# A change to a kernel

A Trainium2 kernel in Tile for eight cores. Each change is traced through the code before it is run; then its result is given, and at the end why.

## The inputs

From the reference program:

~~~python
D_MODEL = 1024
BATCH = 1
SEQ = 256
DEPTH = 2
HEAD_DIM = 64
ROT_DIM = HEAD_DIM // 4
ROPE_THETA = 500000.0
NORM_EPS = 1e-6
Q_BLOCK = 128
D_FF = 2816
SB_HEADS = 4
NSA_HEADS = 8
NSA_GROUPS = 2
NSA_HPG = NSA_HEADS // NSA_GROUPS
NSA_CMP_LEN = 32
NSA_CMP_STRIDE = 16
NSA_CMP_HIDDEN = 2 * HEAD_DIM
NSA_SEL_LEN = 64
NSA_SEL_N = 16
NSA_WINDOW = 512
NSA_FORCED_SCORE = 1.0e4
DSA_HEADS = 4
DSA_IDX_HEADS = 8
DSA_IDX_DIM = 32
DSA_IDX_ROT = DSA_IDX_DIM // 4
DSA_TOPK = 256
SB_W = SB_HEADS * HEAD_DIM
NSA_QW = NSA_HEADS * HEAD_DIM
NSA_KVW = NSA_GROUPS * HEAD_DIM
DSA_QW = DSA_HEADS * HEAD_DIM
IN_WIDTHS = (SB_W, SB_W, SB_W,
             NSA_QW, NSA_KVW, NSA_KVW, NSA_KVW, NSA_KVW, NSA_KVW, NSA_KVW, 3 * NSA_HEADS,
             DSA_QW, HEAD_DIM, HEAD_DIM, DSA_IDX_HEADS * DSA_IDX_DIM, DSA_IDX_DIM, DSA_IDX_HEADS)
D_IN = sum(IN_WIDTHS)
kernel_name = "hybrid_sb_nsa_dsa_macaron"
_drawn_inputs = setup_float32
def setup_float32(seed: int = 0) -> dict:
    key = jax.random.key(0)
    ks = jax.random.split(key, 21)
    f32 = jnp.float32
    def normal(k, shape, scale):
        return jax.random.normal(k, shape, f32) * scale
    def gain(k, shape):
        return 1.0 + 0.02 * jax.random.normal(k, shape, f32)
    D, L = D_MODEL, DEPTH
    cmp_in = NSA_CMP_LEN * HEAD_DIM
    return {
        "x": jax.random.normal(ks[0], (BATCH, SEQ, D), f32),
        "ffn1_norm": gain(ks[1], (L, D)),
        "ffn1_w_gu": normal(ks[2], (L, D, 2 * D_FF), D ** -0.5),
        "ffn1_w_down": normal(ks[3], (L, D_FF, D), D_FF ** -0.5),
        "mix_norm": gain(ks[4], (L, D)),
        "w_in": normal(ks[5], (L, D, D_IN), D ** -0.5),
        "w_gate": normal(ks[6], (L, D, 3 * D), D ** -0.5),
        "nsa_q_norm": gain(ks[7], (L, HEAD_DIM)),
        "nsa_k_norm": gain(ks[8], (L, 3, HEAD_DIM)),
        "nsa_cmp_pe": normal(ks[9], (L, 2, NSA_CMP_LEN, HEAD_DIM), 0.1),
        "nsa_cmp_w1": normal(ks[10], (L, 2, cmp_in, NSA_CMP_HIDDEN), cmp_in ** -0.5),
        "nsa_cmp_w2": normal(ks[11], (L, 2, NSA_CMP_HIDDEN, HEAD_DIM), NSA_CMP_HIDDEN ** -0.5),
        "dsa_q_norm": gain(ks[12], (L, HEAD_DIM)),
        "dsa_k_norm": gain(ks[13], (L, HEAD_DIM)),
        "w_br_a": normal(ks[14], (L, SB_W, D), SB_W ** -0.5),
        "w_br_b": normal(ks[15], (L, NSA_QW, D), NSA_QW ** -0.5),
        "w_br_c": normal(ks[16], (L, DSA_QW, D), DSA_QW ** -0.5),
        "w_out": normal(ks[17], (L, D, D), D ** -0.5),
        "ffn2_norm": gain(ks[18], (L, D)),
        "ffn2_w_gu": normal(ks[19], (L, D, 2 * D_FF), D ** -0.5),
        "ffn2_w_down": normal(ks[20], (L, D_FF, D), D_FF ** -0.5),
    }
def setup_float32(seed=0):
    import zlib
    import numpy as np
    out = dict(_drawn_inputs(seed))
    spreads = {}
    factors = {'ffn1_norm': 3.049,
     'nsa_q_norm': 8.0,
     'nsa_k_norm': 8.0,
     'dsa_q_norm': 8.0,
     'dsa_k_norm': 8.0,
     'ffn2_norm': 4.399}
    for name, (base, spread) in spreads.items():
        noise = np.random.default_rng([zlib.crc32(name.encode()), seed]).standard_normal(out[name].shape)
        drawn = base * np.exp(spread * noise) if base else spread * noise
        out[name] = jnp.asarray(drawn.astype(out[name].dtype))
    for name, factor in factors.items():
        out[name] = (out[name] * factor).astype(out[name].dtype)
    return out
def setup_inputs():
    return {k: jnp.asarray(v).astype(jnp.bfloat16) for k, v in setup_float32(0).items()}
~~~

## The kernel

This version passes the check below. Parts that the changes do not touch are left out, as marked.

~~~python
import contextlib
import numpy as np
import concourse.bass as bass
from concourse import mybir
F32 = mybir.dt.float32
F16 = mybir.dt.float16
BF16 = mybir.dt.bfloat16
AF = mybir.ActivationFunctionType
OP = mybir.AluOpType
AX = mybir.AxisListType
A8 = ("core_a", "core_b", "hbm")
G8 = [list(range(8))]
# ... lines 13 to 19 left out
HS = [slice(0, 128), slice(128, 256)]
# ... lines 21 to 35 left out
def _consts():
# ... lines 37 to 40 left out
    def unit(kind):
        C = np.ones((64, 256)); S = np.zeros((64, 256)); R = np.zeros((64, 64))
        A = np.zeros((64, 64)); B = np.ones(64)
# ... lines 44 to 70 left out
    for c in range(8):
        for ti, (k0, k1) in enumerate(((kC, kB), (kE, kF))):
            for h, kk in enumerate((k0[c], k1[c])):
                C, S, R, A, B = unit(kk)
# ... lines 75 to 99 left out
    cc, sc = _rope(16 * np.arange(16) + 31, 16)
# ... lines 101 to 122 left out
def _body(tc, ins, outs):
    nc = tc.nc
    V, S, P, T, Q = nc.vector, nc.scalar, nc.gpsimd, nc.tensor, nc.sync
    K = {k: nc.inline_tensor(v, name="cst_" + k) for k, v in _consts().items()}
    SPLIT_MIX = [2, 1]
    IDX = [True, True]
    SPLIT_F = {(0, 0): 2, (0, 1): 1, (1, 0): 1, (1, 1): 1}
    with tc.sbuf_pool(name="w", bufs=1) as wp, tc.sbuf_pool(name="a1", bufs=1) as ap1, \
# ... lines 131 to 133 left out
        def ps_s(shape, dt=F32, name="ps_s"):
            return pss.tile(shape, dt, name=name, tag="s")
        def ps_t(shape, dt=F32, name="ps_t"):
            return pst.tile(shape, dt, name=name, tag="t")
        def ps_o(shape, dt=F32, name="ps_o"):
            return pso.tile(shape, dt, name=name, tag="o")
        hist = []
        def load(out, in_, gate=None, depth=None, eng=Q):
            d = eng.dma_start(out=out, in_=in_)
            if gate is not None:
                tc.add_manual_dep(d.ins, gate.ins.name, SYNC, reason="load after gate")
# ... lines 145 to 220 left out
        win, wgt, wbr, wout, cw1 = {}, {}, {}, {}, {}
# ... lines 222 to 242 left out
        def load_cw1(l, parts=(0, 1), **kw):
            c1 = cw1.get(l)
            if c1 is None:
# ... lines 246 to 249 left out
        def load_br(l, **kw):
            w = wp.tile([128, 8, 128], BF16, name=f"wbr{l}")
# ... lines 252 to 256 left out
            wbr[l] = w
# ... lines 258 to 277 left out
        onet = ap1.tile([128, 1], F32, name="onet")
        V.memset(onet[:], 1.0)
# ... lines 280 to 284 left out
        for i in range(2):
            t_ = ap1.tile([128, 256], F32, name=f"ssr{i}")
            P.memset(t_[:], 0.0)
            ssr2.append(t_)
        QE = ap1.tile([128, 8, 32], F16, name="QE")
        QL = ap1.tile([128, 8, 32], F16, name="QL")
        QF = ap1.tile([128, 8, 32], F16, name="QF")
        QD = ap1.tile([128, 8, 32], F16, name="QD")
        QDl = ap1.tile([128, 8, 32], F16, name="QDl")
        for q_ in (QE, QL, QF, QD, QDl):
            P.memset(q_[:], 0.0)
        s16 = ap1.tile([128, 16], F16, name="s16")
        P.memset(s16[:], 0.0)
        vcz = ap1.tile([128, 2, 64], F16, name="vcz")
        P.memset(vcz[:], 0.0)
        pcat = ap1.tile([128, 128], F16, name="pcat")
        P.memset(pcat[:], 0.0)
        cbuf = ap1.tile([128, 257], F32, name="cbuf")
        P.memset(cbuf[:], 0.0)
        zb = ap1.tile([128, 256], BF16, name="zb")
        V.memset(zb[:], 0.0)
        def warm(n):
            if n:
                p_ = ps_t([128, 256])
                for _ in range(n):
                    T.matmul(p_[:], zb[:, 0:128], zb[:], start=True, stop=True)
        warm(14)
# ... lines 312 to 315 left out
        hx = [ap2.tile([128, 8, 256], F16, name="hx0", tag="gx"), ap1.tile([128, 8, 256], F16, name="hx1", tag="VT")]
        sqj = ap1.tile([128, 1024], BF16, name="sqj", tag="gO")
# ... lines 318 to 321 left out
        def squares_x(t):
            S.activation(sqj[:], xtm[:, t], AF.Square, accum_out=ssx[:, t:t + 1])
            V.tensor_scalar(dgx[:, t], identb[:], ssx[:, t:t + 1], None, OP.mult)
        def flip(t):
            px = [ps_s([128, 4, 128], BF16), ps_t([128, 4, 128], BF16)]
# ... lines 327 to 330 left out
        def prep(t, ks=range(8)):
            for k in ks:
                S.activation(hx[0][:, k, HS[t]], xT[t][:, k], AF.Copy, scale=g0[:, k:k + 1])
                V.scalar_tensor_tensor(
                    hx[1][:, k, HS[t]], xT[t][:, k], g0[:, k:k + 1], hx[0][:, k, HS[t]], OP.mult, OP.subtract)
# ... lines 336 to 343 left out
        def rstd_half(rstd, pm, h):
            lnm = ap2.tile([128, 128], F32, name="lnh", tag="lnh")
            S.activation(lnm[:], pm[:], AF.Ln, bias=epst[:, 0:1])
            S.activation(rstd[:, HS[h]], lnm[:], AF.Exp, scale=-0.5)
        def make_rstd(pm):
            rstd = ap2.tile([128, 256], F32, name="rstd", tag="rstd")
            lnm = ap1.tile([128, 256], F32, name="lnm", tag="lnm")
            S.activation(lnm[:], pm[:], AF.Ln, bias=epst[:, 0:1])
            S.activation(rstd[:], lnm[:], AF.Exp, scale=-0.5)
            return rstd
# ... lines 354 to 358 left out
        def setup_own():
# ... lines 360 to 362 left out
            V.tensor_scalar(goh[:], go[:], 0.5, None, OP.mult)
# ... lines 364 to 372 left out
        def pre_gain(gi, h, x):
            P.tensor_scalar(state["xog"][:, HS[h]], x[:, HS[h]], go[:, gi:gi + 1], None, OP.mult)
        def setup_norms():
# ... lines 376 to 381 left out
            V.tensor_tensor(G[:], SELt, nT[:].unsqueeze(1).to_broadcast([128, 4, 13]), OP.mult)
# ... lines 383 to 387 left out
        def make_Cg(l):
            Cg = ap1.tile([128, 2, 256], F32, name="Cg", tag="Cg")
            for t in range(2):
                P.tensor_scalar(Cg[:, t], CSt[:, 0, t], gcol[:, 2 * l + t:2 * l + t + 1], None, OP.mult)
            return Cg
        pets = {}
        def make_pet(l):
            pet = ap2.tile([64, 32], BF16, name="pet", tag="pet")
            pp = ps_t([64, 32], BF16)
            T.transpose(pp[:], peT[:, l], identb[0:32, 0:32])
            V.tensor_copy(pet[:], pp[:])
            pets[l] = pet
        def gate_up(l, f, t, h, gx, ns, lead=None):
            w = wgu[l, f]
            o, n = TS[t]
            if (l, f, t) == (0, 0, 0):
                p_ = [ps_s([128, 128]), ps_o([128, 128])]
                order = [(4 * kh + k, s, g) for kh in range(2) for s in range(ns) for g in range(2) for k in range(4)]
            else:
                pgt_ = ps_s([128, 2, 128])
                p_ = [pgt_[:, 0], pgt_[:, 1]]
                order = [(k, s, g) for g in range(2) for s in range(ns) for k in range(8)]
            for k, s, g in order:
                T.matmul(p_[g][0:n], w[:, k, g, t:256:2] if t < 2 else w[:, k, g, 256:352], gx[s][:, k, HS[h]],
                         start=(k == 0 and s == 0), stop=(k == 7 and s == ns - 1))
            return p_
        def lead_in(l, f, gx, get_pm):
            rstd = ap2.tile([128, 256], F32, name="rstd", tag="rstd")
            rstd_half(rstd, get_pm(0), 0)
            return gate_up(l, f, 0, 0, gx, 1), rstd
        def ffn(cc, sems, hid, l, f, gx, ns, get_pm, lead, hooks=None):
            hooks = hooks or {}
            hown = ap2.tile([128, 3, 256], F16, name="hown", tag="hown")
            first = (l, f) == (0, 0)
            rstd = None
            if not first:
                lead, rstd = lead
            scaled = rstd is not None
            if not scaled:
                rstd = ap2.tile([128, 256], F32, name="rstd", tag="rstd")
            pieces = [(h, t) for h in range(2) for t in range(3)]
            live = {}
            def s1(i):
                h, t = pieces[i]
                n = TS[t][1]
                pgu = lead if i == 0 else gate_up(l, f, t, h, gx, ns)
                if i == 0 and first:
                    flip(1)
                if i == 0 and not scaled:
                    rstd_half(rstd, get_pm(0), 0)
                gs = ap2.tile([128, 128], F32, name="gs", tag="gs")
                V.tensor_tensor(gs[0:n], pgu[0][0:n], rstd[0:n, HS[h]], OP.mult)
                V.tensor_scalar(gs[0:n], gs[0:n], -40.0, None, OP.max)
                sil = ap2.tile([128, 128], F32, name="sil", tag="sil")
                S.activation(sil[0:n], gs[0:n], AF.Exp, scale=-1.0)
                us = ap2.tile([128, 128], F32, name="us", tag="us")
                V.tensor_tensor(us[0:n], pgu[1][0:n], rstd[0:n, HS[h]], OP.mult)
                P.tensor_tensor(us[0:n], us[0:n], gs[0:n], OP.mult)
                live[i] = (n, sil, us)
                if i == 1:
                    live["pm"] = get_pm(1)
            def s2(i):
                n, sil, us = live[i]
                S.activation(sil[0:n], sil[0:n], AF.Ln, bias=onet[0:n, 0:1])
                if i == 1:
                    lnb = ap2.tile([128, 128], F32, name="lnh", tag="lnh")
                    S.activation(lnb[:], live.pop("pm")[:], AF.Ln, bias=epst[:, 0:1])
                S.activation(sil[0:n], sil[0:n], AF.Exp, scale=-1.0)
                if i == 1:
                    S.activation(rstd[:, HS[1]], lnb[:], AF.Exp, scale=-0.5)
            def s3(i):
                h, t = pieces[i]
                n, sil, us = live.pop(i)
                return V.tensor_tensor(hown[0:n, t, HS[h]], sil[0:n], us[0:n], OP.mult)
            def exchange(ids):
                sem = next(sems)
                inc = 0
                parts = [hid[0:TS[pieces[i][1]][1], pieces[i][1], :, HS[pieces[i][0]]] for i in ids]
                for part, i in zip(parts, ids):
# ... lines 467 to 470 left out
                    inc += cc.remote_dma_broadcast_einops(part, hown[0:TS[t][1], t, HS[h]], remote_sem=sem,
                                                          repeat="R p f -> S p R f")
# ... lines 473 to 476 left out
                cc.wait_inc(sem, inc, acquire=parts)
# ... lines 478 to 487 left out
            pd = [ps_o([128, 128]), ps_o([128, 128])]
            def down(h, t):
                n = TS[t][1]
                for r in range(8):
                    T.matmul(pd[h][:], wd[0:n, r, t], hid[0:n, t, r, HS[h]], start=(t == 0 and r == 0),
# ... lines 493 to 498 left out
            return pd, rest, lambda: down(1, 2)
        def gather_x(scale, gi, ns, gnext):
            g = (goh if scale == 0.5 else go)[:, gi:gi + 1]
            own = ap2.tile([128, 2, 256], F16, name="own", tag="own")
            gx = [(ap2, ap1)[s].tile([128, 8, 256], F16, name=f"gx{s}", tag=("gx", "gxl")[s]) for s in range(ns)]
# ... lines 504 to 508 left out
            def half(cc, sems, h, pd, fill=None, loads=None, early=None, idle=0, late=False):
                hs = HS[h]
                sem0, sem1 = next(sems), next(sems)
                if h == 0:
                    prev.append(state["xo"])
                    state["xo"] = ap2.tile([128, 256], F32, name="xn", tag="xo")
                xo, xn = prev[0], state["xo"]
                V.scalar_tensor_tensor(own[:, 0, hs], pd[:], g, state["xog"][:, hs], OP.mult, OP.add)
                i1 = cc.remote_dma_broadcast_einops(gx[0][:, :, hs], own[:, 0, hs], remote_sem=sem0,
                                                    repeat="R p f -> S p R f")
                e_ = V.scalar_tensor_tensor(xn[:, hs], pd[:], float(scale), xo[:, hs], OP.mult, OP.add)
                if early is not None:
                    early(e_)
                S.activation(sq[:, hs], xn[:, hs], AF.Square)
                i2 = 0
                if ns == 2:
                    V.scalar_tensor_tensor(own[:, 1, hs], xn[:, hs], go[:, gi:gi + 1], own[:, 0, hs],
                                           OP.mult, OP.subtract)
                    i2 += cc.remote_dma_broadcast_einops(gx[1][:, :, hs], own[:, 1, hs], remote_sem=sem1,
                                                         repeat="R p f -> S p R f")
                got = fill() if fill is not None and not late else None
                pss_ = ps_t([1, 128])
                T.matmul(pss_[:], oneb[:], sq[:, hs], start=True, stop=True)
                warm(idle)
                c = S.copy(sso[:, hs], pss_[:])
                i2 += cc.remote_dma_broadcast_einops(ssr[0:8, hs], sso[:, hs], remote_sem=sem1,
                                                     repeat="R p f -> S (R p) f")
                if loads is not None:
                    loads(c)
                cc.wait_inc(sem0, i1, acquire=[gx[0][:, :, hs]])
                got = fill() if late else got
                cc.wait_inc(sem1, i2, acquire=[ssr[0:8, hs]] + [gx_[:, :, hs] for gx_ in gx[1:]])
                if gnext is not None:
                    pre_gain(gnext, h, xn)
                return got
            outs_ = [gx_[:] for gx_ in gx] + [ssr[0:8]]
            def get_pm(h):
                pm = ps_t([128, 128])
                T.matmul(pm[:], onesf[0:8], ssr[0:8, HS[h]], start=True, stop=True)
                return pm
            return gx, ssr, get_pm, half, outs_
        def project(l, t, s, h, gx, ns, pz):
            if t < 2:
                if s == 0:
                    pz[t, h] = (ps_o, ps_s)[t]([128, 128])
                dst = pz[t, h][:]
            else:
                if s == 0 and h == 0:
                    pz[t] = ps_s([128, 256])
                dst = pz[t][:, HS[h]]
            for k in range(8):
                T.matmul(dst, win[l][:, k, t], gx[s][:, k, HS[h]], start=(k == 0 and s == 0),
                         stop=(k == 7 and s == ns - 1))
        def mixer(l, gx, ns, ssr, get_pm, Cg, pz, load_kv, load_at, load_cm, after_a, after_o, load_gm):
            KV = ap1.tile([128, 8, 256], F16, name="KV", tag="KV")
            VT = ap1.tile([64, 8, 256], F16, name="VT", tag="VT")
            own = ap2.tile([128, 3, 256], F16, name="ownkv", tag="ownkv")
            olo = ap1.tile([128, 2, 256], F16, name="olo", tag="olo")
            def squares(t, h):
# ... lines 568 to 571 left out
                S.activation(zg[:], z[:], AF.Copy, scale=gcol[:, 2 * l + t:2 * l + t + 1])
                return sq, zg
            def rotate(t, h, sq, zg):
                pa = ps_t([128, 128])
                T.matmul(pa[:], RBt[:, 2 + t], sq[:], start=True, stop=False)
                T.matmul(pa[:], BMt[:, t], ssr[:, HS[h]], start=False, stop=True)
                pr = (ps_o, ps_t)[t]([128, 128])
# ... lines 579 to 582 left out
            cc = blk.enter_context(tc.collective(
                replica_groups=G8, sems=7,
                shared_outs=[KV[:], VT[:], QE[0:64], QL[0:64], QF[64:128], QD[64:128], QDl[64:128], cmpg[:]]))
            send = cc.remote_dma_broadcast_einops
            rstd = ap2.tile([128, 256], F32, name="rstd", tag="rstd")
            def a2a(dst, src, sem):
                return send(dst, src, remote_sem=cc.sems[sem], rearrange="R p (S t) -> S p R t",
                            sizes=dict(t=32))
            def turned(t, h, sq, zg):
# ... lines 592 to 611 left out
                if t == 0:
                    if h == 0:
                        load_kv(klast)
                    i0 = send(KV[:, :, hs], own[:, 0, hs], remote_sem=cc.sems[(0, 5)[h]], repeat="R p f -> S p R f")
                    cc.wait_inc(cc.sems[(0, 5)[h]], i0, acquire=[KV[:, :, hs]])
# ... lines 617 to 623 left out
            if ns == 2:
                project(l, 2, 1, 0, gx, ns, pz)
            turned(1, 0, *sk[1])
            for s in range(ns):
                project(l, 0, s, 1, gx, ns, pz)
            sk = [squares(0, 1)]
            for s in range(ns):
                project(l, 1, s, 1, gx, ns, pz)
            sk.append(squares(1, 1))
            turned(0, 1, *sk[0])
            project(l, 2, 0, 1, gx, ns, pz)
            turned(1, 1, *sk[1])
            if ns == 2:
                project(l, 2, 1, 1, gx, ns, pz)
            for h in range(2):
                rstd_half(rstd, get_pm(h), h)
            ph = ps_o([128, 16])
# ... lines 641 to 649 left out
            def own_hz():
                V.tensor_copy(cb[:], ph[:, 15:16])
                V.tensor_scalar(hz[:], ph[:, 0:15], cb[:, 0:1], -80.0, OP.add, OP.max)
            def own_out():
                V.tensor_tensor(s16[:, 0:15], he[:], hz[:], OP.mult)
# ... lines 655 to 657 left out
            def own_send(pc):
                c = S.copy(cown[:], pc[:])
                i6 = send(cmpg[:], cown[:], remote_sem=cc.sems[6], repeat="R p f -> S (R p) f")
                load_cm(c)
                cc.wait_inc(cc.sems[6], i6, acquire=[cmpg[:]])
                blk.close()
            own_mlp()
            warm((0, 6)[l])
# ... lines 666 to 668 left out
            V.tensor_tensor(own[:, 2], pz[2][:], rstd[:], OP.mult)
            i4 = a2a(QD[64:128], own[64:128, 2], 4)
            if IDX[l]:
                t32c = ap1.tile([128, 256], F32, name="t32c", tag="t32")
                V.tensor_tensor(t32c[64:128], pz[2][64:128], rstd[64:128], OP.mult)
# ... lines 674 to 677 left out
            i3 = send(VT[:], own[0:64, 2], remote_sem=cc.sems[3], repeat="R p f -> S p R f")
            load_at(m)
            cc.wait_inc(cc.sems[1], i1, acquire=[QE[0:64]] + ([QL[0:64]] if IDX[l] else []))
            pq = [ps_s([128, 2, 128]), ps_t([128, 2, 128])]
# ... lines 682 to 687 left out
            warm(3)
            QI = ap1.tile([128, 4, 128], F16, name="QI", tag="QI")
            S.copy(QI[:, 0:nh], pq[0][:, 0:nh])
            S.activation(he[:], hz[:], AF.Exp, scale=-1.0)
            V.tensor_copy(QI[:, 2:2 + nh], pq[1][:, 0:nh])
            cc.wait_inc(cc.sems[2], i2, acquire=[QF[64:128]])
            cc.wait_inc(cc.sems[4], i4, acquire=[QD[64:128]] + ([QDl[64:128]] if IDX[l] else []))
            cc.wait_inc(cc.sems[3], i3, acquire=[VT[:]])
            iwl = ap1.tile([128, 2, 4, 32], F16, name="iwl", tag="iwl")
            pw = ps_t([128, 2])
            for h, qd in enumerate((QD, QDl)[0:nh]):
                V.tensor_tensor(iwl[:, h], qd[:, 5].unsqueeze(1).to_broadcast([128, 4, 32]),
                                h16[:, 132:136].unsqueeze(2).to_broadcast([128, 4, 32]), OP.mult)
            sgl = ap1.tile([128, 32], F32, name="sgl", tag="sgl")
            P.tensor_scalar(sgl[:], QD[:, 4], -40.0, None, OP.max)
            pL = [ps_s([128, 256]), ps_s([128, 256])]
# ... lines 704 to 711 left out
            V.tensor_scalar(selw[:, 0], selT, iw[:, 0:1], None, OP.mult)
            rl = ap1.tile([128, 2, 256], F32, name="rl", tag="rl")
            S.activation(he[:], he[:], AF.Ln, bias=onet[:, 0:1])
            S.activation(rl[:, 0], pL[0][:], AF.Relu)
            S.activation(rl[:, 1], pL[1][:], AF.Relu)
            S.activation(selw[:, 1], selT, AF.Copy, scale=iw[:, 1:2])
            S.activation(he[:], he[:], AF.Exp, scale=-1.0)
            psc = ps_o([128, 256])
            T.matmul(psc[:], identb[:], causal, start=True, stop=False)
            pz_ = ps_s([128, 256])
# ... lines 722 to 728 left out
            def topk(*fns):
                r = tk["r"]
                m8 = ap2.tile([128, 8], F32, name="m8", tag="m8")
                V.max(m8[:], tk["cur"][:])
                if fns:
                    fns[0]()
                V.match_replace(sc[r % 2][:], m8[:], tk["cur"][:], -3e38)
                for f in fns[1:]:
                    f()
                tk["cur"] = sc[r % 2]
                tk["r"] = r + 1
            qg = (QE[:, 0:4].rearrange("p r t -> p (r t)"), QF[:, 0:4].rearrange("p r t -> p (r t)"))
            def scores(g):
                psg = ps_s([128, 2, 256])
# ... lines 743 to 746 left out
            S.activation(sgl[:], sgl[:], AF.Exp, scale=-1.0)
            S.activation(sgl[:], sgl[:], AF.Ln, bias=onet[:, 0:1])
            S.activation(sgl[:], sgl[:], AF.Exp, scale=-1.0)
            gl = ap1.tile([128, 4, 32], F16, name="gl", tag="gl")
            P.tensor_tensor(gl[:], sgl[:].unsqueeze(1).to_broadcast([128, 4, 32]),
                            h16[:, 128:132].unsqueeze(2).to_broadcast([128, 4, 32]), OP.mult)
            na = ap1.tile([128, 256], F32, name="na", tag="na")
            S.activation(na[:], pz_[:], AF.Abs)
            S.activation(na[:], na[:], AF.Exp, scale=-0.125)
            S.activation(na[:], na[:], AF.Ln, bias=onet[:, 0:1])
            rp = ap1.tile([128, 256], F32, name="rp", tag="rp")
            V.tensor_scalar(rp[:], pz_[:], 0.0, 0.125, OP.max, OP.mult)
# ... lines 759 to 766 left out
            for g in range(2):
                S.activation(vcz[32:64, g], cmpg[32:64], AF.Copy, scale=VG[32:64, g:g + 1])
            S.activation(kss[:], kss[:], AF.Ln, scale=1.0 / 64, bias=epst[0:32, 0:1])
            S.activation(kss[:], kss[:], AF.Exp, scale=-0.5)
            kcn = ap1.tile([32, 64], F32, name="kcn", tag="kcn")
            S.activation(kcn[:], cmpg[0:32], AF.Copy, scale=kss[:, 0:1])
            P.tensor_tensor(kcn[:], kcn[:], kn0[0:32, l], OP.mult)
            kr = ap1.tile([32, 4, 8], F32, name="kr", tag="kr")
            cs_, sn_ = f32c[0:32, 128:136], f32c[0:32, 136:144]
            P.tensor_tensor(kr[:, 0:2], kcn[:, 0:16].rearrange("p (a b) -> p a b", a=2),
                            cs_.unsqueeze(1).to_broadcast([32, 2, 8]), OP.mult)
            P.tensor_tensor(kr[:, 2:4], kcn[:, 0:16].rearrange("p (a b) -> p a b", a=2),
                            sn_.unsqueeze(1).to_broadcast([32, 2, 8]), OP.mult)
            kc16 = ap1.tile([32, 64], F16, name="kc16", tag="kc16")
            P.tensor_copy(kc16[:, 16:64], kcn[:, 16:64])
            P.tensor_tensor(kc16[:, 0:8], kr[:, 0], kr[:, 3], OP.subtract)
            P.tensor_tensor(kc16[:, 8:16], kr[:, 1], kr[:, 2], OP.add)
            Vt = ap1.tile([128, 2, 9, 64], F16, name="Vt", tag="Vt")
            def turn_v(t):
                pv = ps_t([128, 9, 64], F16)
                ts_ = slice(t * 128, t * 128 + 128)
                for u in range(8):
                    T.transpose(pv[:, u], VT[:, u, ts_], ident16[0:64, 0:64])
                T.transpose(pv[:, 8], KV[0:64, 6, ts_], ident16[0:64, 0:64])
                return pv
            pvs = [turn_v(0)]
            sg = ap1.tile([128, 3, 256], F32, name="sg", tag="sg")
            pg = [ps_s([128, 2, 256])] * 2
            def gates(b):
                if b == 2:
                    pg.append(ps_s([128, 256]))
                p_ = pg[b][:, b] if b < 2 else pg[2][:]
                for k in range(8):
                    T.matmul(p_, wgt[l][:, k, b], gx[0][:, k], start=(k == 0), stop=(k == 7))
            pvs.append(turn_v(1))
            nct = ap1.tile([128, 1], F32, name="nct", tag="nct")
            gate = ap1.tile([128, 6], F32, name="gate", tag="gate")
            wsb = ap1.tile([128, 256], F16, name="wsb", tag="wsb")
            topk(lambda: V.tensor_tensor_scan(cbuf[:, 1:257], rp[:], na[:], 0.0, OP.add, OP.add))
            V.tensor_scalar(nct[:], cbuf[:, 256:257], -1.0, None, OP.mult)
            V.scalar_tensor_tensor(rp[:], pz_[:], 0.125, cbuf[:, 0:256], OP.mult, OP.add)
            topk(lambda: V.tensor_copy(gate[:], pgt[:]))
            S.copy(Vt[:, 0], pvs[0][:])
            S.activation(wsb[:], rp[:], AF.Exp, bias=nct[:, 0:1])
# ... lines 811 to 813 left out
            for g in range(2):
                nm_.append(ap2.tile([128, 2], F32, name="nm", tag="nm"))
                den_.append(ap2.tile([128, 2], F32, name="den", tag="den"))
                pn_.append(ap2.tile([128, 2, 256], F16, name="pn", tag="pn"))
            def soft_max(g):
                V.reduce_max(nm_[g][:], psg[g][:], AX.X)
            def soft_neg(g):
                V.tensor_scalar(nm_[g][:], nm_[g][:], -0.125, None, OP.mult)
            def soft_exp(g):
                for b in range(2):
                    S.activation(pn_[g][:, b], psg[g][:, b], AF.Exp, scale=0.125, bias=nm_[g][:, b:b + 1],
                                 accum_out=den_[g][:, b:b + 1])
            def turn(src, diag):
                pt = ps_t([128, 2, 128])
                for t in range(2):
                    T.matmul(pt[:, t], src[:, t * 128:t * 128 + 128], diag, start=True, stop=True)
                return pt
            def kept(pt, eng):
                dst = ap2.tile([128, 2, 128], F16, name="pT", tag="pT")
                eng(dst[:], pt[:])
                return dst
            OA = ap2.tile([128, 6, 32], F16, name="OA", tag="OA")
# ... lines 836 to 841 stand in the diff
                rc = ap2.tile([128, 2], F32, name="rc", tag="rc")
                V.reciprocal(rc[:], den_[g][:])
                dg = ap2.tile([128, 2, 128], F16, name="dg", tag="dg")
                for b in range(2):
                    P.tensor_scalar(dg[:, b], ident16, rc[:, b:b + 1], gate[:, 3 * g + 1 + b:3 * g + 2 + b], OP.mult, OP.mult)
                dg_.append(dg)
            topk(lambda: soft_max(0), lambda: soft_neg(0))
            S.copy(Vt[:, 1], pvs[1][:])
            soft_exp(0)
            pt_w = turn(wsb, ident16)
            warm(8)
# ... lines 853 to 857 left out
            pcs = ps_o([128, 2, 15])
            for g in range(2):
                T.matmul(pcs[:, g], qg[g], kcT[:, 16 * g:16 * g + 15], start=True, stop=False)
                T.matmul(pcs[:, g], identb[:], cmask, start=False, stop=True)
            topk(lambda: soft_max(1), lambda: soft_neg(1))
            wT = kept(pt_w, S.copy)
            soft_exp(1)
            po = ps_o([128, 2, 32])
            for h in range(4):
                for t in range(2):
# ... lines 868 to 873 stand in the diff
            gates(2)
            nmc = ap2.tile([128, 2], F32, name="nmc", tag="nmc")
            pe_ = ap2.tile([128, 2, 15], F32, name="pec", tag="pec")
            denc = ap2.tile([128, 2], F32, name="denc", tag="denc")
            def comp_max():
                V.reduce_max(nmc[:], pcs[:], AX.X)
                V.tensor_scalar(nmc[:], nmc[:], -1e20, -0.125, OP.max, OP.mult)
            topk(lambda: diag(1), comp_max)
            branch(1)
            for g in range(2):
                S.activation(pe_[:, g], pcs[:, g], AF.Exp, scale=0.125, bias=nmc[:, g:g + 1], accum_out=denc[:, g:g + 1])
            pon = ps_o([128, 128])
            def values(g, pts):
                hs = slice(64 * g, 64 * g + 64)
                for b in range(2):
                    for t in range(2):
                        T.matmul(pon[hs], Vt[:, t, 4 + 2 * b + g], pts[b][:, t], start=(b == 0 and t == 0), stop=False)
            values(0, pts0)
            pt1 = [turn(pn_[1][:, b], dg_[1][:, b]) for b in range(2)]
            psd = ps_s([128, 256])
# ... lines 894 to 906 stand in the diff
            pcT = ap1.tile([128, 128], F16, name="pcT", tag="pcT")
            S.copy(pcT[:], pct[:])
            for g in range(2):
                T.matmul(pon[64 * g:64 * g + 64], vcz[:, g], pcT[:], start=False, stop=True)
            oa_ = S.copy(OA[:, 0:4].rearrange("p j t -> p (j t)"), pon[:])
# ... lines 912 to 925 stand in the diff
            V.reciprocal(den[:], den[:])
            dgd = ap2.tile([128, 128], F16, name="dgd", tag="dgd")
            V.tensor_scalar(dgd[:], ident16, den[:, 0:1], None, OP.mult)
# ... lines 929 to 940 stand in the diff
                        T.matmul(pod[64 * h:64 * h + 64], Vt[:, t, 8], pT[:, t, 64 * h:64 * h + 64], start=(t == 0), stop=(t == 1))
                ocp = V.tensor_copy(OC[:].rearrange("p j t -> p (j t)"), pod[:])
                ic = cc.remote_dma_broadcast_einops(gC[:], OC[:], remote_sem=cc.sems[1], repeat="R p u t -> S p R u t")
                after_o(ocp)
                cc.wait_inc(cc.sems[0], ia, acquire=[gA[:]])
                mg = []
                for b, us_ in ((0, (4, 5)), (1, (0, 1, 2, 3))):
                    pb = ps_s([128, 256])
                    for u in us_:
                        T.matmul(pb[:], wbr[l][:, u], gA[:, :, u], start=(u == us_[0]), stop=(u == us_[-1]))
                    mg.append(pb)
                m0 = ap1.tile([128, 256], F32, name="m0", tag="m0")
                def gated(b, h):
                    dst = m0 if b == 0 else mg[b]
                    V.tensor_tensor(dst[:, HS[h]], mg[b][:, HS[h]], sg[:, b, HS[h]], OP.mult)
                def plus(h):
                    V.tensor_tensor(m0[:, HS[h]], mg[1][:, HS[h]], m0[:, HS[h]], OP.add)
                gated(0, 0)
                gated(1, 0)
                gated(0, 1)
                plus(0)
                gated(1, 1)
                cc.wait_inc(cc.sems[1], ic, acquire=[gC[:]])
            pb = ps_o([128, 256])
            for u in range(2):
                T.matmul(pb[:], wbr[l][:, 6 + u], gC[:, :, u], start=(u == 0), stop=(u == 1))
            warm(18)
            mo = ap2.tile([128, 256], F16, name="mo", tag="mo")
            gm = ap1.tile([128, 8, 256], F16, name="gm", tag="gm")
            gx2, ssr_, get_pm2, half, outs_ = gather_x(1.0, 4 + l, 1, 1 if l == 0 else None)
            with tc.collective(replica_groups=G8, shared_outs=[gm[:]] + outs_, sems=6) as cc:
                sems = iter(cc.sems)
                for h in range(2):
                    hs = HS[h]
                    sem = next(sems)
                    V.tensor_tensor(pb[:, hs], pb[:, hs], sg[:, 2, hs], OP.mult)
                    if h == 0:
                        plus(1)
                    m = V.tensor_tensor(mo[:, hs], pb[:, hs], m0[:, hs], OP.add)
                    i = cc.remote_dma_broadcast_einops(gm[:, :, hs], mo[:, hs], remote_sem=sem, repeat="R p f -> S p R f")
                    cc.wait_inc(sem, i, acquire=[gm[:, :, hs]])
                load_gm(m)
                pd = [ps_o([128, 128]), ps_o([128, 128])]
                def w_out(h):
                    for k in range(8):
                        T.matmul(pd[h][:], wout[l][:, k], gm[:, k, HS[h]], start=(k == 0), stop=(k == 7))
                w_out(0)
                half(cc, sems, 0, pd[0], lambda: w_out(1), idle=4)
                lead = half(cc, sems, 1, pd[1], lambda: (gate_up(l, 1, 0, 0, gx2, 1), None), x2 if l == 0 else None,
                            None, 4, True)
            return gx2, get_pm2, lead
        Cgs = {}
        def mix_setup():
            setup_norms()
            make_pet(0)
            make_pet(1)
            Cgs[0] = make_Cg(0)
        def in0a(g):
            load_cw1(0, parts=(0,), gate=g)
        def in0b(g):
            load_cw1(0, parts=(1,), gate=g)
        def kv0(g):
            load_wgt(0, parts=(0,), gate=g)
        def at0(g):
            load_wgt(0, parts=(1, 2), gate=g)
            load_br(0, gate=g)
        def cm0(g):
            load_out(0, gate=g)
            load_gu(0, 1, gate=g)
            load_cw1(1, gate=g)
            late.append(load_win(1, parts=(0, 1, 2, 3), gate=g))
        late = []
        def ao0(g):
            load_dn(0, 1, parts=(0,), gate=g)
            late[0](6, gate=g)
            load_gu(1, 0, parts=(1,), gate=g)
        def gm0(g):
            load_dn(0, 1, parts=(1,), gate=g)
        def x2(g):
            load_dn(0, 1, parts=(2,), gate=g)
            load_gu(1, 0, parts=(0, 2, 3), gate=g)
        def f1a(g):
            load_dn(1, 0, parts=(0,), gate=g)
        def f1(g):
            load_dn(1, 0, parts=(1,), gate=g)
        def h1(*parts):
            def go_(g):
                for i in parts:
                    late[0](i, gate=g)
            return go_
        def q1(g):
            load_dn(1, 0, parts=(2,), gate=g)
# ... lines 1033 to 1037 left out
        def kv1(g):
            load_wgt(1, parts=(0,), gate=g)
        def at1(g):
            load_wgt(1, parts=(1, 2), gate=g)
            load_br(1, gate=g)
        def cm1(g):
            load_out(1, gate=g)
            load_gu(1, 1, gate=g)
            load_dn(1, 1, gate=g)
# ... lines 1047 to 1050 left out
        gx, get_pm, lead = hx, pm_first, gate_up(0, 0, 0, 0, hx, 2)
        for l in range(NL):
            ns = SPLIT_MIX[l]
            gxn, ssr, get_pmn, half, outs_ = gather_x(0.5, 2 + l, ns, 4 + l)
            hid = hidden()
            with tc.collective(replica_groups=G8, shared_outs=[hid[:]] + outs_, sems=7) as cc:
                sems = iter(cc.sems)
                pd, rest, last = ffn(cc, sems, hid, l, 0, gx, SPLIT_F[l, 0], get_pm, lead,
                                          {1: lambda m: setup_own()} if l == 0 else hooks1)
                half(cc, sems, 0, pd[0], rest, (in0a, in1a)[l])
# ... lines 1061 to 1066 left out
                def fill():
                    for t in range(3):
                        project(l, t, 0, 0, gxn, ns, pz)
                half(cc, sems, 1, pd[1], fill, (in0b, in1b)[l])
            gx, get_pm, lead = mixer(l, gxn, ns, ssr, get_pmn, Cgs[l], pz, (kv0, kv1)[l], (at0, at1)[l], (cm0, cm1)[l], oa0,
                                    (ao0, skip)[l], (gm0, skip)[l])
            hid = hidden()
            if l == 0:
                gxn, ssr, get_pmn, half, outs_ = gather_x(0.5, 1, 1, 3)
                with tc.collective(replica_groups=G8, shared_outs=[hid[:]] + outs_, sems=7) as cc:
                    sems = iter(cc.sems)
                    pd, rest, last = ffn(cc, sems, hid, 0, 1, gx, 1, get_pm, lead)
                    half(cc, sems, 0, pd[0], rest, f1a)
                    last()
                    lead = half(cc, sems, 1, pd[1], lambda: lead_in(1, 0, gxn, get_pmn), None, f1)
                gx, get_pm = gxn, get_pmn
        xb = ap1.tile([128, 256], BF16, name="xb")
        sent_ = ap1.tile([1, 8], F32, name="sent")
        xt = ap1.tile([128, 2, 128], BF16, name="xt")
        fo = ap1.tile([128, 2, 8, 128], BF16, name="fo", tag="KV")
        with tc.collective(replica_groups=G8, shared_outs=[hid[:], fo[:]], sems=5) as cc:
            sems = iter(cc.sems)
            pd, rest, last = ffn(cc, sems, hid, 1, 1, gx, 1, get_pm, lead)
            for h in range(2):
                if h == 1:
                    rest()
                    last()
                sem = next(sems)
                V.scalar_tensor_tensor(xb[:, HS[h]], pd[h][:], 0.5, state["xo"][:, HS[h]], OP.mult, OP.add)
                pt = ps_t([128, 128], BF16)
                T.transpose(pt[:], xb[:, HS[h]], identb[:])
                V.tensor_copy(xt[:, h], pt[:])
                i = cc.remote_dma_broadcast_einops(fo[:, h], xt[:, h], remote_sem=sem, repeat="R p f -> S p R f")
                if h == 1:
                    sent = P.memset(sent_[:], 0.0)
                cc.wait_inc(sem, i, acquire=[fo[:, h]])
# ... lines 1103 to 1106 left out
~~~

## The check

Each version is built for the chip and then run in the instruction-level simulator with its race detector on. The run must end, and the outputs must be finite and agree with the reference within bounds. A version can fail by a data race, a semaphore race, a deadlock, NaN or inf, wrong values, a read of memory that it has not written, or a refusal by the build. The simulator fills memory that was never written with NaN and refuses most reads of bytes that still belong to an earlier tile. Tile gives a tile its slot at its first write; tiles of one tag take their slots in the order in which the code first writes them, while other ready work may be reordered; a deadlock over slots is found when the kernel is built.

## Change 1, to the kernel above

~~~diff
--- before.py
+++ after.py
@@ -836,6 +836,7 @@
             OC = ap2.tile([128, 2, 32], F16, name="OC", tag="OC")
             def branch(b):
                 V.tensor_tensor(sg[:, b], pg[b][:, b] if b < 2 else pg[2][:], rstd[:], OP.mult)
+            def floor(b):
                 P.tensor_scalar(sg[:, b], sg[:, b], -40.0, None, OP.max)
             dg_ = []
             def diag(g):
@@ -868,6 +869,7 @@
                     T.matmul(po[64 * (h // 2):64 * (h // 2) + 64, h % 2], Vt[:, t, h],
                              wT[:, t, 32 * h:32 * h + 32], start=(t == 0), stop=(t == 1))
             topk(lambda: diag(0), lambda: branch(0))
+            floor(0)
             S.copy(OA[:, 4:6], po[:])
             pt0 = [turn(pn_[0][:, b], dg_[0][:, b]) for b in range(2)]
             pts0 = [kept(p_, S.copy) for p_ in pt0]
@@ -894,13 +896,12 @@
             T.matmul(psd[:], QF[:, 4:8].rearrange("p r t -> p (r t)"), KV[:, 6], start=True, stop=False)
             T.matmul(psd[:], identb[:], causal, start=False, stop=True)
             pts1 = [kept(p_, S.copy) for p_ in pt1]
-            def comp():
-                V.tensor_scalar(denc[:], denc[:], 1e-20, None, OP.max)
-                V.reciprocal(denc[:], denc[:])
-                for g in range(2):
-                    V.tensor_scalar(pcat[:, 32 + 16 * g:47 + 16 * g], pe_[:, g], denc[:, g:g + 1], gate[:, 3 * g:3 * g + 1],
-                                    OP.mult, OP.mult)
-            topk(comp, lambda: branch(2))
+            P.tensor_scalar(denc[:], denc[:], 1e-20, None, OP.max)
+            for g in range(2):
+                P.tensor_scalar(pcat[:, 32 + 16 * g:47 + 16 * g], pe_[:, g], denc[:, g:g + 1], gate[:, 3 * g:3 * g + 1],
+                                OP.divide, OP.mult)
+            floor(1)
+            topk()
             values(1, pts1)
             pct = ps_t([128, 128], F16)
             T.transpose(pct[:], pcat[:], ident16)
@@ -912,14 +913,15 @@
             if l == 0:
                 after_a(oa_)
             topk()
-            S.activation(sg[:], sg[:], AF.Exp, scale=-1.0)
-            warm(8)
+            S.activation(sg[:, 0:2], sg[:, 0:2], AF.Exp, scale=-1.0)
+            warm(6)
             dm = ap1.tile([128, 256], F32, name="dm", tag="dm")
             V.tensor_scalar(dm[:], tk["cur"][:], -2e38, NEG, OP.is_gt, OP.mult)
             sd = ap1.tile([128, 256], F32, name="sd", tag="sd")
             nm = ap2.tile([128, 1], F32, name="nmd", tag="nmd")
             V.tensor_tensor_reduce(out=sd[:], in0=psd[:], in1=dm[:], op0=OP.add, op1=OP.min, scale=-0.125,
                                    scalar=3e38, accum_out=nm[:])
+            branch(2)
             den = ap2.tile([128, 1], F32, name="dend", tag="dend")
             pnd = ap2.tile([128, 256], F16, name="pnd", tag="pnd")
             S.activation(pnd[:], sd[:], AF.Exp, scale=-1.0, bias=nm[:, 0:1], accum_out=den[:])
@@ -929,12 +931,16 @@
             ptd = turn(pnd, dgd[:])
             warm(2)
             pT = kept(ptd, V.tensor_copy)
-            S.activation(sg[:], sg[:], AF.Ln, bias=onet[:, 0:1])
-            S.activation(sg[:], sg[:], AF.Exp, scale=-1.0)
+            S.activation(sg[:, 0:2], sg[:, 0:2], AF.Ln, bias=onet[:, 0:1])
+            S.activation(sg[:, 0:2], sg[:, 0:2], AF.Exp, scale=-1.0)
             gA = ap1.tile([128, 8, 6, 32], F16, name="gA", tag="gO")
             gC = ap1.tile([128, 8, 2, 32], F16, name="gC", tag="gC")
             with tc.collective(replica_groups=G8, shared_outs=[gA[:], gC[:]], sems=2) as cc:
                 ia = cc.remote_dma_broadcast_einops(gA[:], OA[:], remote_sem=cc.sems[0], repeat="R p u t -> S p R u t")
+                floor(2)
+                S.activation(sg[:, 2], sg[:, 2], AF.Exp, scale=-1.0)
+                S.activation(sg[:, 2], sg[:, 2], AF.Ln, bias=onet[:, 0:1])
+                S.activation(sg[:, 2], sg[:, 2], AF.Exp, scale=-1.0)
                 pod = ps_o([128, 64])
                 for h in range(2):
                     for t in range(2):
~~~

### Trace

**1. Inventory, in diff order.**
- `branch(b)` loses its Pool clamp. A new closure `floor(b)` holds it, acting on `sg[:, b]` (SBUF, F32).
- `floor(0)` is called after the `topk` that runs `diag(0)` and `branch(0)`.
- `comp()` is removed. Its work goes to Pool: max on `denc`, then two `tensor_scalar` with `OP.divide, OP.mult` into `pcat` columns 32..46 and 48..62. `reciprocal` is gone.
- `floor(1)` is called there, and that `topk` now has no arguments, so `branch(2)` leaves it.
- The first Exp covers `sg[:, 0:2]`, and `warm(8)` becomes `warm(6)`.
- `branch(2)` is called after `V.tensor_tensor_reduce`. It touches `pg[2]` (PSUM tag "s"), `rstd` and `sg[:, 2]`.
- The Ln and second Exp cover `sg[:, 0:2]`. Inside the collective, after the `gA` send, come `floor(2)` and Exp, Ln, Exp on `sg[:, 2]`.

No tile, tag, semaphore or shape is added.

**2. Does every gate slice still get each stage once, in order?**
- Slice 0: `branch(0)` writes `sg[:, 0]` as the last function of its `topk`. `floor(0)` follows directly, then the Exp, Ln and Exp over `0:2`.
- Slice 1: `branch(1)` stands after `topk(lambda: diag(1), comp_max)`. `floor(1)` comes later, still ahead of `S.activation(sg[:, 0:2], ... AF.Exp, scale=-1.0)`.
- Slice 2: `branch(2)` comes after the reduce, then `floor(2)`, then three activations of its own.

For x = -40 the chain is exp(40) ≈ 2.4e17, ln(1 + that) ≈ 40, exp(-40): finite. For x = 0 it gives 1, 0.693, 0.5. Each slice is a sigmoid exactly once.

**3. Is slice 2 read before its last Exp?** The readers are `gated(b, h)` with b = 0 and 1, and `V.tensor_tensor(pb[:, hs], pb[:, hs], sg[:, 2, hs], OP.mult)` in the later collective. Only the last uses slice 2, and it follows the new activations in code. Tile derives the Vector, Pool and Scalar waits from these accesses to `sg`, so the chain is ordered across three engines. The calls to `branch(0)` and `branch(1)` also precede the readers of slices 0 and 1, and `branch(2)` that of slice 2, so no slice reaches the product unwritten.

**4. Does the later read of `pg[2]` hold a PSUM slot that another tile needs?** `gates(2)` makes it with `pg.append(ps_s([128, 256]))`. The next tag "s" tile is `psd`, first written before the old `branch(2)` as well, so those two already had to be live together unless the old read released one first. In the old order, `psd`'s first write stood ahead of the `topk` holding `branch(2)`, and `psd` was read only after it. In the new order `psd` is read by `tensor_tensor_reduce`, then `pg[2]` by `branch(2)`.

The following "s" tiles are the two `pb = ps_s([128, 256])` under `for b, us_`, after both reads. No "s" tile is written in between in the printed text: the middle uses `ps_t` (`pct`, `warm`, `turn`) and `ps_o` (`pod`). The buffer count is on a left-out line, but the set of simultaneously live "s" tiles does not grow. A slot cycle through the moved read has no edge to close it.

**5. Could `psd` need the slot of `pg[2]`?** If it did, `psd`'s first matmul would wait on `branch(2)`. In the old order `branch(2)` depended only on `gates(2)` and earlier Vector work, so that wait could have been met. In the new order `branch(2)` sits on Vector behind `tensor_tensor_reduce`, which reads `psd`: a cycle if the "s" tag had that few slots. Step 4's claim is therefore too strong and depends on the count.

Earlier code bounds it. `pz_ = ps_s(...)` is read by `V.scalar_tensor_tensor(rp[:], pz_[:], ...)`, which is after `pg = [ps_s([128, 2, 256])] * 2` in text. `psg` tiles are used by `soft_max(0)` and `soft_max(1)`, and `soft_exp(1)` comes before `gates(2)`. When `pg[2]` and `psd` are written, the "s" tiles in code order are `psg[0]`, `psg[1]`, `pg[0]`, `pg[2]`, `psd`, with any left-out ones unknown. The last reader of `pg[0]` is `branch(1)`, before `psd`; both `psg` tiles are finished by `soft_exp(1)`. With two or more slots, `psd` can take a slot freed by `pg[0]` or a `psg`.

One slot is impossible: `pL = [ps_s([128, 256]), ps_s([128, 256])]` has both tiles live for the two Relu reads, and their uses follow the pair. With two slots, `psd` takes the one `pg[0]` leaves after `branch(1)`, which needs nothing later. No cycle remains.

**6. Are the Pool operands legal?** `pe_`, `denc`, `gate`, `pcat` and `sg` are SBUF tiles; the PSUM reads (`pg`, `psd`) stay on Vector. The Trainium skill states that GpSimd cannot reach PSUM; no moved Pool instruction tries. `denc[:, g:g + 1]` and `gate[:, 3 * g:3 * g + 1]` are two [128, 1] F32 scalars, the same form as the Pool call in `diag`. The output is 15 F16 columns, matching `pe_[:, g]`. Whether GpSimd implements `divide`, the Trainium skill does not say; this remains a residual uncertainty.

**7. Values of the division.** `tensor_scalar` computes `(pe_ / denc) * gate`; before it was `(pe_ * (1/denc)) * gate`. For a row with everything masked, `comp_max` makes the bias at most 1.25e19, the exponentials vanish, `denc` becomes 1e-20 and 0 / 1e-20 = 0. Visible rows with a true maximum have a sum of at least about 1. Rounding differs only in last bits.

**8. Ordering around `pcat` and `denc`.** `denc` is an `accum_out` of two Scalar activations, then Pool max in place, then Pool divides. Pool program order alone is no barrier between Q7 cores, but all operands keep their partitions, so each core reads its own bytes, and Tile tracks the dependency. `T.transpose(pct[:], pcat[:], ident16)` follows both writes in code. Columns 47 and 63 keep the zeros of `P.memset(pcat[:], 0.0)`. `gate` was written by Vector in an earlier `topk`, long before.

**9. `topk()` with no functions.** `if fns` is false, `fns[1:]` is empty, and max plus `match_replace` still run. The round count and the `tk["r"]` alternation are unchanged. A bare `topk()` already stands below it.

**10. New work inside the collective.** `floor(2)` and the activations depend on `branch(2)`, not on `gA`, `gC` or a semaphore; the send of `OA` does not depend on them. If Pool waits for peers at the send, those peers need nothing from this core's `floor(2)`. Counts `ia` and `ic` and their waits are untouched. `rstd` has no later tile of its tag before `branch(2)`. `warm(6)` only removes two matmuls that each use `start=True, stop=True`.

**11. Weighing.** The riskiest new access is the late Vector read of `pg[2]` behind `psd`; with two slots `branch(1)` frees the slot `psd` needs, and the two-tile `pL` shows at least two slots. The remaining doubt is Pool `divide`. No fault was established, so the forecast is a pass.

Verdict before the run: it passes the check (chance of passing: 86 in 100).

### Result

The version was refused by the build.

~~~text
AssertionError: tensor_scalar on nc.gpsimd: op0=divide and op1=mult must each be one of bypass, add, subtract, mult, max, min, is_equal, is_gt, is_ge, is_le, is_lt, the Pool engine's TENSOR_SCALAR op set (neuron-cc: NCC_IXCG966 "Instruction engine check failed (Pool)"; a bit-vector op pair is a Vector-engine-only form there, NCC_IBIR766). not_equal and the bit-vector ops run on nc.vector.tensor_scalar; divide, pow, mod and abs_max on neither engine's tensor_scalar
~~~

## Trying a fix

The message refuses a `tensor_scalar` on `nc.gpsimd` with `op0=divide` and `op1=mult`. Of these two only `divide` is outside the Pool op set that it lists. The trace's step 6 left this open as a doubt. The one printed call with that pair is the new `pcat` write in `for g in range(2)`, where the change folded the removed `V.reciprocal(denc[:], denc[:])` into `OP.divide`. The message rules out `divide` in Vector's `tensor_scalar` too, so moving the call back would not help. A repair has to supply 1/`denc` after the 1e-20 floor and leave two multiplications. `V.reciprocal` before the loop does so, and `diag` already pairs it with a Pool `OP.mult, OP.mult`. The other changed Pool calls use `OP.max`, which is listed; no other printed call divides.

~~~diff
--- before.py
+++ after.py
@@ -898,7 +898,8 @@
             pts1 = [kept(p_, S.copy) for p_ in pt1]
             P.tensor_scalar(denc[:], denc[:], 1e-20, None, OP.max)
+            V.reciprocal(denc[:], denc[:])
             for g in range(2):
                 P.tensor_scalar(pcat[:, 32 + 16 * g:47 + 16 * g], pe_[:, g], denc[:, g:g + 1], gate[:, 3 * g:3 * g + 1],
-                                OP.divide, OP.mult)
+                                OP.mult, OP.mult)
             floor(1)
             topk()
~~~

Both Pool operators are now in the listed set, and `pcat` again receives `pe_` times 1/`denc` times `gate`, with the floor applied first. Tile orders the Pool, Vector, Pool chain through `denc`, and no tile or semaphore count changes. The reciprocal waits only for the Exps and the floor, so it adds no slot cycle. The refusal may have hidden a fault in the late `branch(2)` read, whose slot count rests on an unprinted line; two slots appear enough, so a pass is likely. Chance of passing: 91 in 100.

The patched version passed the check.

The run confirms that the build accepts the `OP.mult, OP.mult` pair and that the outputs stay within bounds; the patched version was not run on a chip. The patch cures the fault for the check. It gives up the fused quotient and puts a Vector step between two Pool steps. "The reciprocal waits only for the Exps and the floor" is false: it also stands behind earlier Vector work, such as `branch(1)`.

## Why change 1 failed

The rule comes from the build's own message: every op of a `tensor_scalar` must belong to the set of the engine that runs it, and the quotient is in neither engine's. Before the change, `comp()` kept within it: `V.reciprocal(denc[:], denc[:])` formed the inverse, and the `tensor_scalar` that wrote `pcat` only multiplied. Shapes, ordering and values play no part in the refusal.

On a chip. The build refuses this version, so no program exists and nothing reaches a chip.

The trace in hindsight. Step 6 reached the deciding instruction and left it as "a residual uncertainty". It compared the call with `diag` only for its scalar operands, though `diag` uses `OP.mult, OP.mult` and runs `V.reciprocal(rc[:], den_[g][:])` before its Pool call. The printed Pool `tensor_scalar` calls of the version before the change use only mult and max. That pattern was a warning, not proof, and should have weighed more than a pass at 86.

Step 5's sentence "One slot is impossible" is not shown by `pL`, and step 11 repeats the inference: a `ps_s` call claims no slot before its first write, and the writes to `pL` stand on left-out lines. The conclusion itself, that no slot cycle arises, is borne out: the patched version keeps the late `branch(2)` and was built and passed.

To carry over. When a change moves arithmetic to Pool's `tensor_scalar` or fuses a reciprocal into it, check each op against the set the message lists; divide is in neither engine's.
